# A change to a kernel

A Trainium2 kernel in Tile for eight cores. Each change is traced through the code before it is run; then its result is given, and at the end why.

## The inputs

From the reference program:

~~~python
D_MODEL = 1024
BATCH = 1
SEQ = 512
DEPTH = 2
CTX_LEN = 256
GRID_W = 64
MIX_WIDTH = D_MODEL
GLA_HEADS = 4
GLA_DV = MIX_WIDTH // 2 // GLA_HEADS
GLA_DK = GLA_DV // 2
GLA_RANK = 16
GLA_TAU = 16.0
GLA_CHUNK = 64
GLA_K_W = GLA_HEADS * GLA_DK
GLA_V_W = GLA_HEADS * GLA_DV
FOURIER_GROUPS = 4
FOURIER_WIDTH = MIX_WIDTH // 4
CONV_GROUPS = 4
CONV_WIDTH = MIX_WIDTH - GLA_V_W - FOURIER_WIDTH
CONV_K = 3
FFN_HIDDEN = -(-8 * D_MODEL // (3 * 256)) * 256
RMS_EPS = 1e-6
N_MOD = 6
STATE_COLS = GLA_K_W + GLA_V_W + 2 * GLA_RANK
IN_COLS = STATE_COLS + GLA_K_W + GLA_V_W + FOURIER_WIDTH + 3 * CONV_WIDTH
STATE_SPLITS = [GLA_K_W, GLA_K_W + GLA_V_W, GLA_K_W + GLA_V_W + GLA_RANK]
kernel_name = "hybrid_gla_fourier_conv_dit_block"
_drawn_inputs = setup_float32
def setup_float32(seed: int = 0) -> dict:
    key = jax.random.key(0)
    ks = jax.random.split(key, 24)
    f32 = jnp.float32
    D = D_MODEL
    def nrm(k, shape, scale):
        return jax.random.normal(k, shape, f32) * scale
    def gain(k, shape):
        return 1.0 + 0.05 * jax.random.normal(k, shape, f32)
    return {
        "x": nrm(ks[0], (BATCH, SEQ, D), 1.0),
        "c": nrm(ks[1], (BATCH, D), 1.0),
        "ctx": nrm(ks[2], (BATCH, CTX_LEN, D), 1.0),
        "c_ctx": nrm(ks[3], (D,), 1.0),
        "w_mod": nrm(ks[4], (DEPTH, D, N_MOD * D), 0.5 * D ** -0.5),
        "b_mod": nrm(ks[5], (DEPTH, N_MOD * D), 0.02),
        "g_mix_pre": gain(ks[6], (DEPTH, D)),
        "g_mix_post": gain(ks[7], (DEPTH, D)),
        "g_ffn_pre": gain(ks[8], (DEPTH, D)),
        "g_ffn_post": gain(ks[9], (DEPTH, D)),
        "w_in": nrm(ks[10], (DEPTH, D, IN_COLS), D ** -0.5),
        "w_dec_f": nrm(ks[11], (DEPTH, GLA_RANK, GLA_K_W), GLA_RANK ** -0.5),
        "b_dec_f": nrm(ks[12], (DEPTH, GLA_K_W), 0.1),
        "w_dec_b": nrm(ks[13], (DEPTH, GLA_RANK, GLA_K_W), GLA_RANK ** -0.5),
        "b_dec_b": nrm(ks[14], (DEPTH, GLA_K_W), 0.1),
        "gla_norm_w": gain(ks[15], (DEPTH, GLA_V_W)),
        "conv_w": nrm(ks[16], (DEPTH, CONV_K, CONV_WIDTH), CONV_K ** -0.5),
        "conv_b": nrm(ks[17], (DEPTH, CONV_WIDTH), 0.02),
        "w_out": nrm(ks[18], (DEPTH, MIX_WIDTH, D), MIX_WIDTH ** -0.5),
        "w_ffn_in": nrm(ks[19], (DEPTH, D, 2 * FFN_HIDDEN), D ** -0.5),
        "w_ffn_out": nrm(ks[20], (DEPTH, FFN_HIDDEN, D), FFN_HIDDEN ** -0.5),
    }
def setup_float32(seed=0):
    import zlib
    import numpy as np
    out = dict(_drawn_inputs(seed))
    spreads = {}
    factors = {'ctx': 2.79,
     'c_ctx': 4.06,
     'g_mix_post': 3.214,
     'g_ffn_post': 3.18,
     'b_dec_f': 4.914,
     'b_dec_b': 4.862,
     'gla_norm_w': 5.357,
     'conv_b': 8.0}
    for name, (base, spread) in spreads.items():
        noise = np.random.default_rng([zlib.crc32(name.encode()), seed]).standard_normal(out[name].shape)
        drawn = base * np.exp(spread * noise) if base else spread * noise
        out[name] = __import__('jax').numpy.asarray(drawn.astype(out[name].dtype))
    for name, factor in factors.items():
        out[name] = (out[name] * factor).astype(out[name].dtype)
    return out
def setup_inputs():
    return {k: jnp.asarray(v).astype(jnp.bfloat16) for k, v in setup_float32(0).items()}
~~~

## The kernel

This version passes the check below. Parts that the changes do not touch are left out, as marked.

~~~python
import math
from contextlib import nullcontext
import numpy as np
import ml_dtypes
import concourse.bass as bass
from concourse import mybir
from concourse.kernels.custom_comms.mesh import tile_mesh_einops_device
DT = mybir.dt
BF = DT.bfloat16
F32 = DT.float32
AF = mybir.ActivationFunctionType
OP = mybir.AluOpType
GROUPS = [list(range(8))]
ALL = ("core_a", "core_b", "hbm")
HEAD = ("core_a", "core_b")
EPS = 1e-6
KT = 8
NS = 22
def input_shard_spec():
    return {
        "x": (None, ALL, None),
        "ctx": (None, ALL, None),
        "w_dec_f": (None, None, HEAD),
        "b_dec_f": (None, HEAD),
        "w_dec_b": (None, None, HEAD),
        "b_dec_b": (None, HEAD),
        "conv_w": (None, None, ALL),
        "conv_b": (None, ALL),
    }
def _consts():
    p = np.arange(128)
    j, i = p[:, None], p[None, :]
    same = (j // 64) == (i // 64)
    jc, ic = j % 64, i % 64
    parts = {}
    parts["ident"] = np.eye(128)
    parts["ones"] = np.full((128, 128), 1.0 / 1024)
    parts["blk32"] = ((j // 32) == (i // 32)) / 128.0
    e = np.zeros((128, 128))
    e[0] = np.asarray(EPS, ml_dtypes.bfloat16).astype(float)
    e[1] = EPS - e[0]
    parts["eps"] = e
    parts["one"] = np.ones((128, 96))
    s = -1.0 / 16.0
    parts["mid_f"] = same * ((jc <= ic) * 1.0 - (jc <= 31)) * s
    parts["mid_b"] = same * ((jc >= ic) * 1.0 - (jc >= 32)) * s
    parts["cum_f"] = same * (jc <= ic) * s
    parts["cum_b"] = same * (jc >= ic) * s
    parts["rem_f"] = same * (jc > ic) * s
    parts["rem_b"] = same * (jc < ic) * s
    parts["msk_f"] = same * (jc <= ic) * 1.0
    parts["msk_b"] = same * (jc >= ic) * 1.0
    ev = (p < 64) * s
    od = (p >= 64) * s
    parts["ind_f"] = np.stack([ev, od], 1)
    parts["ind_b"] = np.stack([od, ev], 1)
    f = np.arange(256)
    m = np.zeros((128, 4, 256))
    for a in range(4):
        col = 32 * (p // 16) + 4 * (p % 8) + a
        same_g = (col[:, None] // 64) == (f[None, :] // 64)
        ang = 2 * np.pi * ((col % 64)[:, None] * (f % 64)[None, :] % 64) / 64
        m[:, a, :] = same_g * np.where(((p // 8) % 2 == 0)[:, None], np.cos(ang), -np.sin(ang))
    parts["dftc"] = m.reshape(128, 1024)
    off, cols, o = {}, [], 0
    for k, v in parts.items():
        off[k] = (o, v.shape[1])
        o += v.shape[1]
        cols.append(v)
    return np.concatenate(cols, 1).astype(ml_dtypes.bfloat16), off
def _dft512():
    n = np.arange(512)
    ang = 2 * np.pi * ((n[:, None] * n[None, :]) % 512) / 512
    t = np.stack([np.cos(ang), np.sin(ang)])
    t = t.reshape(2, 4, 128, 512).transpose(2, 0, 1, 3).reshape(128, 4096)
    return t.astype(ml_dtypes.bfloat16)
def _pos():
    n, dim, gw = 512, 1024, 64
    row = np.repeat(np.arange(n // gw), gw).astype(np.float32)
    col = np.tile(np.arange(gw), n // gw).astype(np.float32)
    q = dim // 4
    fr = (1.0 / (10000.0 ** (np.arange(q, dtype=np.float32) / q))).astype(np.float32)
    def enc(v):
        a = (v[:, None] * fr[None, :]).astype(np.float32)
        return np.concatenate([np.sin(a), np.cos(a)], -1)
    pe = np.concatenate([enc(row), enc(col)], -1).astype(np.float32)
    return np.ascontiguousarray(pe.reshape(8, 64, 8, 128).transpose(0, 3, 2, 1)).reshape(8, 128, 512)
def kernel(tc, ins, outs):
    nc = tc.nc
    out = outs[0]
    cst_np, coff = _consts()
    cst_d = nc.inline_tensor(cst_np, name="cst_tab")
    dft_d = nc.inline_tensor(_dft512(), name="dft_tab")
    pos_d = nc.inline_tensor(_pos(), name="pos_tab")
    V, S, T, G = nc.vector, nc.scalar, nc.tensor, nc.gpsimd
    def dma(o, i):
        nc.sync.dma_start(out=o, in_=i)
    with tc.sbuf_pool(name="sb", bufs=1) as sb, tc.sbuf_pool(name="wk", bufs=1) as wk, tc.psum_pool(
        name="ps", bufs=8
    ) as psp:
        def ps(shape, dtype=F32):
            return psp.tile(shape, dtype, name="pst", tag="ps")
        NCST = cst_np.shape[1]
        NC0 = coff["mid_f"][0]
        cst = sb.tile([128, NCST], BF, name="cst")
        dma(cst[:, 0:NC0], cst_d[:, 0:NC0])
        def C(nm):
            o, w = coff[nm]
            return cst[:, o : o + w]
        pid = nc.sync.partition_id()
        wm1 = [sb.tile([128, KT, 256], BF, name="wm1", tag="wm1"), None]
        wm2 = [sb.tile([128, KT, 512], BF, name="wm2", tag="wm2"), None]
        sent = []
        def coll(o, i, **kw):
            with tc.issue_after(sent[-1]) if sent else nullcontext():
                tile_mesh_einops_device(tc, o, i, replica_groups=GROUPS, stream=f"s{len(sent) % 8}", **kw)
            sent.append(
                next(
                    i
                    for i in reversed(nc.cur_bb.bb.instructions)
                    if isinstance(i, mybir.InstRemoteDMABroadcastHostgenTriggerAnt)
                )
            )
        hist, gates = [], []
        def after(d, i, why):
            tc.add_manual_dep(
                d.ins,
                i.ins.name,
                mybir.DependencyInfo(mybir.DependencyClass.Sync, mybir.DependencyReason.DATA),
                reason=why,
            )
        def gate(i):
            gates.append(i)
        def tdma(o, i, depth=3):
            d = nc.sync.dma_start(out=o, in_=i)
            if len(hist) >= depth:
                after(d, hist[-depth], "bound the weight loads in flight")
            while gates:
                after(d, gates.pop(), "keep the weight loads behind the exchanges")
            tc.keep_in_program_order(d)
            hist.append(d)
        def small(o, i):
            tc.keep_in_program_order(nc.sync.dma_start(out=o, in_=i))
        def load_mod1(l):
            for h in range(2):
                tdma(
                    wm1[l][:, 4 * h : 4 * h + 4, :],
                    ins["w_mod"][l, 512 * h : 512 * h + 512, bass.ds(pid * 256, 256)].rearrange(
                        "(k p) c -> p k c", p=128
                    ),
                )
        def load_mod2(l):
            for h in range(4):
                tdma(
                    wm2[l][:, 2 * h : 2 * h + 2, :],
                    ins["w_mod"][l, 256 * h : 256 * h + 256, bass.ds(2048 + pid * 512, 512)].rearrange(
                        "(k p) c -> p k c", p=128
                    ),
                )
        rows2 = sb.tile([16, 128], BF, name="rows2")
        rowsb = sb.tile([96, 128], BF, name="rowsb")
        nc.scalar.dma_start(out=rows2[0:8, :], in_=ins["c"][0, :].rearrange("(k p) -> k p", p=128))
        nc.scalar.dma_start(out=rows2[8:16, :], in_=ins["c_ctx"][:].rearrange("(k p) -> k p", p=128))
        G.dma_start(out=rowsb[:, :], in_=ins["b_mod"][:, :].rearrange("l (q p) -> (l q) p", p=128))
        load_mod1(0)
        xt = sb.tile([96, 1024], BF, name="xt", tag="xt")
        nc.scalar.dma_start(out=xt[32:96, :], in_=ins["x"][0, :, :])
        nc.scalar.dma_start(out=xt[0:32, :], in_=ins["ctx"][0, :, :])
        S.preload_act_table_set("exp_and_others")
        pos = wk.tile([128, KT, 64], F32, name="pos", tag="big_x", bufs=2)
        dma(pos[:], pos_d[bass.ds(pid, 1), :, :].rearrange("o p (k t) -> (o p) k t", k=KT))
        rows = sb.tile([64, 128], BF, name="rows")
        rowsc = sb.tile([8, 32], BF, name="rowsc")
        gnw = sb.tile([128, 2, 4], BF, name="gnw")
        def load_small():
            for n, nm in enumerate(("g_mix_pre", "g_mix_post", "g_ffn_pre", "g_ffn_post")):
                G.dma_start(out=rows[16 * n : 16 * n + 16, :], in_=ins[nm][:, :].rearrange("l (k p) -> (l k) p", p=128))
        def load_conv():
            for l in range(2):
                small(rowsc[4 * l : 4 * l + 3, :], ins["conv_w"][l, :, :])
                small(rowsc[4 * l + 3 : 4 * l + 4, :], ins["conv_b"][l : l + 1, :])
        load_small()
        wA = [sb.tile([128, KT, 224], BF, name=f"wA{l}") for l in range(2)]
        wC = [sb.tile([128, KT, 128], BF, name=f"wC{l}") for l in range(2)]
        wRt = sb.tile([128, KT, 512], BF, name="wR")
        wR = [wRt, wRt]
        wOt = sb.tile([128, KT, 1024], BF, name="wO", tag="wO")
        wO = [wOt, wOt]
        wFt = sb.tile([128, KT, 704], BF, name="wF")
        wF = [wFt, wFt]
        w2t = sb.tile([128, NS, 1024], BF, name="w2")
        w2 = [w2t, w2t]
        wdec = [sb.tile([33, 128], BF, name=f"wdec{l}") for l in range(2)]
        for l in range(2):
            V.memset(wdec[l][0:32, :], 0.0)
        dft = sb.tile([128, 2, 4, 512], BF, name="dft")
        def load_in(l):
            w = ins["w_in"]
            hd = pid // 2
            def src(o, n):
                return w[l, :, bass.ds(o, n)].rearrange("(k p) c -> p k c", p=128)
            tdma(wC[l][:, :, 32:64], w[l, :, 768:800].rearrange("(k p) c -> p k c", p=128), 5)
            small(wdec[l][0:16, 0:64], ins["w_dec_f"][l, :, :])
            small(wdec[l][16:32, 64:128], ins["w_dec_b"][l, :, :])
            small(wdec[l][32:33, 0:64], ins["b_dec_f"][l : l + 1, :])
            small(wdec[l][32:33, 64:128], ins["b_dec_b"][l : l + 1, :])
            tdma(wC[l][:, :, 0:32], src(1824 + pid * 32, 32), 5)
            tdma(wC[l][:, :, 64:96], src(2080 + pid * 32, 32), 5)
            tdma(wC[l][:, :, 96:128], src(2336 + pid * 32, 32), 5)
            tdma(wA[l][:, :, 32:96], src(256 + pid * 64, 64), 5)
            tdma(wA[l][:, :, 96:160], src(hd * 64, 64), 5)
            tdma(wA[l][:, :, 0:32], src(1568 + pid * 32, 32), 5)
            tdma(wA[l][:, :, 160:224], src(800 + hd * 64, 64), 5)
        def load_r(l):
            for hh in range(4):
                tdma(
                    wR[l][:, 2 * hh : 2 * hh + 2, :],
                    ins["w_in"][l, 256 * hh : 256 * hh + 256, 1056:1568].rearrange("(k p) c -> p k c", p=128),
                )
        def load_dft(part):
            dd = dft_d[:, :].rearrange("p (a k n) -> p a k n", a=2, k=4)
            for a in (part,):
                for h in range(2):
                    tdma(dft[:, a, 2 * h : 2 * h + 2, :], dd[:, a, 2 * h : 2 * h + 2, :])
        def load_out(l):
            w = ins["w_out"]
            for h in range(2):
                hs = slice(512 * h, 512 * h + 512)
                tdma(wO[l][:, 6:8, hs], w[l, 768:1024, hs].rearrange("(q a) n -> q a n", a=2))
                tdma(wO[l][:, 4:6, hs], w[l, 512:768, hs].rearrange("(j p) n -> p j n", p=128))
            g = w[l, 0:512, :].rearrange("(q a) n -> q a n", a=4)
            for a in range(4):
                tdma(wO[l][:, a, :], g[:, a, :])
        FB = ((0, 128), (128, 128), (256, 96))
        def load_ffn(l):
            w = ins["w_ffn_in"]
            for k in range(0, KT, 4):
                for h in range(2):
                    tdma(
                        wF[l][:, k : k + 4, 352 * h : 352 * h + 352],
                        w[l, 128 * k : 128 * k + 512, bass.ds(2816 * h + pid * 352, 352)].rearrange(
                            "(k p) c -> p k c", p=128
                        ),
                    )
        def load_ffn2(l, js):
            w = ins["w_ffn_out"][l, :, :].rearrange("(R f) n -> R f n", R=8)
            for j in js:
                i, a = j // 8, j % 8
                b, n = FB[i]
                sv = w[:, b : b + n, :].rearrange("R (p a) n -> R p a n", p=16)
                tdma(w2[l][:, j, :], sv[:, :, a, :])
        load_in(0)
        load_conv()
        for l in range(2):
            small(gnw[:, l, :], ins["gla_norm_w"][l, :].rearrange("(q a) -> q a", a=4))
        NC1 = coff["dftc"][0]
        tdma(cst[:, NC0:NC1], cst_d[:, NC0:NC1])
        ident = C("ident")
        rp2 = ps([128, 16], BF)
        T.transpose(rp2[:], rows2[:], ident[0:16, 0:16])
        par2 = sb.tile([128, 16], F32, name="par2")
        V.tensor_copy(par2[:], rp2[:])
        bmod = sb.tile([128, 96], F32, name="bmod")
        e0 = sb.tile([128, 16], F32, name="e0")
        S.activation(e0[:], par2[:], AF.Tanh, scale=0.5)
        V.tensor_scalar(e0[:], e0[:], 0.5, 0.5, OP.mult, OP.add)
        sc = sb.tile([128, 2, KT], BF, name="sc")
        V.tensor_mul(sc[:].rearrange("p a k -> p (a k)"), e0[:], par2[:])
        par = sb.tile([128, 64], F32, name="par")
        cpar = sb.tile([32, 8], F32, name="cpar")
        def gain_params():
            rb = ps([128, 96], BF)
            T.transpose(rb[:], rowsb[:], ident[0:96, 0:96])
            V.tensor_copy(bmod[:], rb[:])
            rp = ps([128, 64], BF)
            T.transpose(rp[:], rows[0:64, :], ident[0:64, 0:64])
            V.tensor_copy(par[:], rp[:])
        def conv_params():
            rp = ps([32, 8], BF)
            T.transpose(rp[:], rowsc[:, :], ident[0:8, 0:8])
            V.tensor_copy(cpar[:], rp[:])
        res = sb.tile([128, KT, 96], F32, name="res")
        Hs = sb.tile([128, NS, 96], BF, name="Hs")
        hJ = sb.tile([128, KT, 96], BF, name="h")
        streams = {}
        for nm, tl, lo in (("c", 32, 0), ("x", 64, 32)):
            st = dict(nm=nm, tl=tl, lo=lo, T=8 * tl, nt=tl // 16, nch=tl // 8, si=1 if nm == "c" else 0)
            streams[nm] = st
            st["lra"] = sb.tile([33, 8 * tl], BF, name=f"lra_{nm}")
            ns = st["nch"] + (1 if nm == "c" else 0)
            st["ns"] = ns
            st["vblk"] = sb.tile([128, st["nt"], 128], BF, name=f"vblk_{nm}")
            st["d0"] = sb.tile([128, 64, ns], F32, name=f"d0_{nm}")
            st["h"] = hJ[:, :, lo : lo + tl]
        Yc = sb.tile([128, 2, 96], BF, name="Yc")
        Yf = sb.tile([128, 4, 96], BF, name="Yf")
        Yo = sb.tile([128, 4, 96], BF, name="Yo")
        sr = sb.tile([128, 4, 96], BF, name="sr")
        zero = sb.tile([128, 64], BF, name="zero")
        c, x = streams["c"], streams["x"]
        gC = dict(nm="c", lo=0, tl=32, parts=[c])
        gX = dict(nm="x", lo=32, tl=64, parts=[x])
        gJ = dict(nm="j", lo=0, tl=96, parts=[c, x])
        lnexp = [False]
        coef = [{}, {}]
        modt = [sb.tile([128, 48, 2], F32, name=f"modt{l}") for l in range(2)]
        def mod_part(l, parts, later=False):
            nqs = [(2, 4)[p] for p in parts]
            nt_ = sum(nqs)
            mp = ps([128, nt_, 2])
            q0 = 0
            for p, nq in zip(parts, nqs):
                w = (wm1, wm2)[p][l]
                for q in range(nq):
                    for k in range(KT):
                        T.matmul(
                            mp[:, q0 + q, :],
                            w[:, k, 128 * q : 128 * q + 128],
                            sc[:, :, k],
                            start=(k == 0),
                            stop=(k == KT - 1),
                        )
                q0 += nq
            def send():
                ml = sb.tile([128, nt_ * 2], F32, name=f"ml{l}{parts[0]}")
                V.tensor_copy(ml[:], mp[:].rearrange("p q c -> p (q c)"))
                mg = sb.tile([128, 8, nt_ * 2], F32, name=f"mg{l}{parts[0]}")
                coll(mg[:], ml[:], repeat="R p f -> S p R f")
                return lambda: add(mg)
            def add(mg):
# ... lines 331 to 344 left out
        def coefs(l, sub, what):
            m = modt[l]
            b = 24 * sub
            for si in (1, 0):
                if what == "pre":
                    A = sb.tile([128, KT], F32, name=f"cA{l}{si}{sub}")
# ... lines 351 to 354 left out
                else:
                    Gt = sb.tile([128, KT], F32, name=f"cG{l}{si}{sub}")
# ... lines 357 to 359 left out
        def over_t(ap, ks, tl):
            a = ap[:, ks]
            return a.unsqueeze(2).to_broadcast([128, a.shape[1], tl])
        def over_k(ap, ks):
            return ap.unsqueeze(1).to_broadcast([128, ks.stop - ks.start, ap.shape[1]])
        def halves(g):
            return (slice(0, 8),) if g["nm"] == "c" else (slice(0, 4), slice(4, 8))
        def big(g, nm):
            t = "c" if g["nm"] == "c" else "x"
            return wk.tile([128, KT, g["tl"]], BF, name=f"{nm}_{g['nm']}", tag=f"norm_{t}", bufs=2 if t == "c" else 4)
        def rsqrt(out, m, tl, nm):
            s = math.sqrt(0.375)
            y = wk.tile([128, tl], DT.int32, name=f"ry_{nm}")
            V.tensor_scalar(y[:], m.bitcast(DT.int32), -0.5, 1597463007.0, OP.mult, OP.add)
            yf = y[:].bitcast(F32)
            t = wk.tile([128, tl], F32, name=f"rt_{nm}")
            V.tensor_tensor(t[:], m, yf, OP.mult)
            V.scalar_tensor_tensor(t[:], t[:], s, yf, OP.mult, OP.mult)
            V.scalar_tensor_tensor(t[:], t[:], -1.25 / s, t[:], OP.add, OP.mult)
            V.scalar_tensor_tensor(out, t[:], 1.875, yf, OP.add, OP.mult)
        def rstd(sp, g, nm="rstd"):
            tl = g["tl"]
            r = wk.tile([128, tl], BF, name=f"{nm}_{g['nm']}")
            if lnexp[0]:
                t = wk.tile([128, tl], F32, name=f"ln_{g['nm']}")
                S.activation(t[:], sp[:], AF.Ln)
                S.activation(r[:], t[:], AF.Exp, scale=-0.5)
            else:
                rsqrt(r[:], sp[:], tl, g["nm"])
            return r
        def ln_exp(on):
            lnexp[0] = on
            if on:
                S.preload_act_table_set("natural_log_exp_and_others")
        def mean_sq(g, srcs):
            tl = g["tl"]
            sp = ps([128, tl])
            T.matmul(sp[:], C("eps")[0:2, :], C("one")[0:2, 0:tl], start=True, stop=False)
            sq = wk.tile([128, KT, tl], BF, name=f"sq_{g['nm']}", tag="sq_c" if g["nm"] == "c" else "sq_x")
            k0 = 0
            for src, n in srcs:
                S.activation(sq[:, k0 : k0 + n, :], src, AF.Square)
                for k in range(k0, k0 + n):
                    T.matmul(sp[:], C("ones"), sq[:, k, :], start=False, stop=(k == KT - 1))
                k0 += n
            return sp
        def cols(g, st):
            return slice(st["lo"] - g["lo"], st["lo"] - g["lo"] + st["tl"])
        def resv(g, ks=slice(0, 8)):
            return res[:, ks, g["lo"] : g["lo"] + g["tl"]]
        def post(g, l, sub, ysrc, last=None):
            ys = big(g, "ys")
            n = KT // len(ysrc)
            for i, y in enumerate(ysrc):
                ks = slice(n * i, n * i + n)
                for st in g["parts"]:
                    cs = cols(g, st)
                    V.tensor_tensor(
                        ys[:, ks, cs], y[:, :, cs], over_t(coef[l][st["si"], sub, "G"], ks, st["tl"]), OP.mult
                    )
            sp = mean_sq(g, [(y[:], n) for y in ysrc])
# ... lines 421 to 428 left out
        Dq = sb.tile([128, 96], F32, name="Dq")
        def scaled_res(g, l, sub):
            xs = big(g, "xs")
            for ks in halves(g):
                for st in g["parts"]:
                    cs = cols(g, st)
                    V.tensor_tensor(
                        xs[:, ks, cs], res[:, ks, st["lo"] : st["lo"] + st["tl"]],
                        over_t(coef[l][st["si"], sub, "A"], ks, st["tl"]), OP.mult,
                    )
            return xs
        def post_pre(g, l, sub, ysrc, nl, nsub, xs):
# ... lines 441 to 444 left out
            for ks, y in zip(hv, ysrc):
                for st in g["parts"]:
                    cs = cols(g, st)
                    V.tensor_tensor(
                        ys[:, ks, cs], y[:, :, cs], over_t(coef[l][st["si"], sub, "G"], ks, st["tl"]), OP.mult
                    )
            sp, spB, spC = ps([128, tl]), ps([128, tl]), ps([128, tl])
            T.matmul(sp[:], C("eps")[0:2, :], C("one")[0:2, 0:tl], start=True, stop=False)
            sq, q2 = [wk.tile([128, KT, tl], BF, name=f"{n}_{nm}", tag=n) for n in ("sq_x", "sqg")]
# ... lines 454 to 463 left out
            def gain(ks, st):
                cs = cols(g, st)
                V.tensor_tensor(
                    ya[:, ks, cs], ys[:, ks, cs], over_t(coef[nl][st["si"], nsub, "A"], ks, st["tl"]), OP.mult
                )
            for ks in hv:
# ... lines 470 to 473 left out
            def fold(ks):
                V.tensor_tensor(ya[:, ks, :], ya[:, ks, :], over_k(r[:], ks), OP.mult)
                yield
                V.tensor_tensor(xs[:, ks, :], xs[:, ks, :], ya[:, ks, :], OP.add)
                yield
            a = wk.tile([128, tl], F32, name=f"dq_{nm}")
# ... lines 480 to 490 left out
            for st in g["parts"]:
                cs = cols(g, st)
                st["H"] = sb.tile([128, KT, 8, st["tl"]], BF, name=f"H_{st['nm']}")
                for q, ks in enumerate(halves(st)):
                    V.tensor_tensor(xs[:, ks, cs], xs[:, ks, cs], over_k(r2[:, cs], ks), OP.mult)
                    st["hi"] = V.tensor_tensor(
                        st["h"][:, ks, :], xs[:, ks, cs], over_t(coef[nl][st["si"], nsub, "B"], ks, st["tl"]), OP.add
                    )
                    send_h(st, q, ks)
# ... lines 500 to 503 left out
        def pre_stats(g):
            return mean_sq(g, [(resv(g, ks), ks.stop - ks.start) for ks in halves(g)])
        def send_h(st, q, ks):
            hi = st["h"][:, ks, :]
            coll(
                st["H"][:, ks, :, :], hi, repeat="R p k t -> S p k R t")
        def a2a(dst, src, a):
            coll(dst, src, rearrange="R (p a) S t -> S (R p) a t", sizes={"a": a})
        def conv_taps(st, l):
            nm, Tn, t3s = st["nm"], st["T"], st["t3s"]
            z = wk.tile([32, Tn], BF, name=f"z_{nm}")
            ac = wk.tile([32, Tn], BF, name=f"ac_{nm}")
            cw = 4 * l
            V.tensor_tensor(z[:], t3s[64:96, :], t3s[96:128, :], OP.mult)
            V.tensor_scalar(ac[:], z[:], cpar[:, cw + 1 : cw + 2], cpar[:, cw + 3 : cw + 4], OP.mult, OP.add)
            V.scalar_tensor_tensor(
                ac[:, 1:Tn], z[:, 0 : Tn - 1], cpar[:, cw : cw + 1], ac[:, 1:Tn], OP.mult, OP.add
            )
            st["conv"] = z, ac
        def conv_out(st, l):
            nm, Tn, tl, t3s = st["nm"], st["T"], st["tl"], st["t3s"]
            z, ac = st["conv"]
            cw = 4 * l
            P2 = sb.tile([32, 8, tl], BF, name=f"P2_{nm}")
            V.scalar_tensor_tensor(
                ac[:, 0 : Tn - 1], z[:, 1:Tn], cpar[:, cw + 2 : cw + 3], ac[:, 0 : Tn - 1], OP.mult, OP.add
            )
            V.tensor_tensor(P2[:].rearrange("p S t -> p (S t)"), ac[:], t3s[0:32, :], OP.mult)
            a2a(Yc[:, :, st["lo"] : st["lo"] + tl], P2[:], 2)
        def mixer(st, l, state_only, started=None):
            nm, tl, Tn, nt, nch, ns = st["nm"], st["tl"], st["T"], st["nt"], st["nch"], st["ns"]
            H = st["H"]
            rpt = 128 // tl
            vblk = st["vblk"]
            def hk(k):
                return H[:, k, :, :]
            wid = 128 if state_only else 160
            v0 = wid - 128
            tk = wk.tile([128, nt, wid], BF, name=f"tk_{nm}")
# ... lines 543 to 570 left out
            lg = wk.tile([128, nt, 128], BF, name=f"lg_{nm}")
            S.activation(lg[:], gp[:], AF.Softplus, scale=-1.0)
            yield
            if not state_only:
                t3s = wk.tile([128, Tn], BF, name=f"t3s_{nm}")
# ... lines 576 to 583 left out
            def keys():
                p_ = ps([128, Tn])
                for k in range(KT):
                    T.matmul(p_[:], wA[l][:, k, 96:224], hk(k), start=(k == 0), stop=(k == KT - 1))
                ks, qs = [wk.tile([128, Tn], BF, name=f"kq{i}_{nm}") for i in range(2)]
                S.activation(ks[0:64, :], p_[0:64, :], AF.Copy)
                S.activation(qs[64:128, :], p_[64:128, :], AF.Copy, scale=0.125)
                V.tensor_copy(ks[64:128, :], ks[0:64, :])
                V.tensor_copy(qs[0:64, :], qs[64:128, :])
                kq.extend((ks, qs))
# ... lines 594 to 597 left out
            for m in range(nt):
                for d, nmd in enumerate(("rem_f", "rem_b")):
                    T.matmul(
                        ul[:, m, 64 * d : 64 * d + 64], C(nmd), lg[:, m, 64 * d : 64 * d + 64], start=True, stop=True
# ... lines 602 to 607 left out
            e4 = wk.tile([128, nt, 2, 64], BF, name=f"e4_{nm}")
# ... lines 609 to 617 left out
            Sd = wk.tile([128, 64, ns], BF, name=f"S_{nm}")
            def intra():
                for nmm, scales in (("mid", (1.0, -1.0)), ("cum", (1.0,))):
                    gm = ps([128, Tn])
                    for m in range(nt):
                        for d, dn in enumerate("fb"):
                            T.matmul(
                                gm[64 * d : 64 * d + 64, 128 * m : 128 * m + 128],
# ... lines 626 to 630 left out
                    for sc_ in scales:
                        e = wk.tile([128, Tn], BF, name=f"ex{len(es)}_{nm}")
# ... lines 633 to 651 left out
            def scan():
                (ds,) = dss
                V.tensor_tensor_scan(
                    Sd[:].rearrange("p v s -> p (v s)"),
                    st["d0"][:].rearrange("p v s -> p (v s)"),
                    ds[:].rearrange("p v s -> p (v s)"),
                    0.0,
                    OP.mult,
                    OP.add,
                )
                if nm == "c":
                    st["sfin"] = Sd[:, :, ns - 1]
            def weighted():
                qp, kn, qg = es
                ks, qs = kq
                V.tensor_tensor(qp[:], qp[:], qs[:], OP.mult)
                V.tensor_tensor(kn[:], kn[:], ks[:], OP.mult)
                V.tensor_tensor(qg[:], qg[:], qs[:], OP.mult)
# ... lines 670 to 685 left out
            for d, dn in enumerate("fb"):
                sp = ps([128, nt, 128])
                for m in range(nt):
                    cs = slice(128 * m, 128 * m + 128)
                    T.matmul(
                        sp[:, m, :],
                        kn[64 * d : 64 * d + 64, cs],
                        qp[64 * d : 64 * d + 64, cs],
                        start=True,
                        stop=True,
                    )
                P_ = wk.tile([128, nt, 128], BF, name=f"P{d}_{nm}")
# ... lines 698 to 700 left out
            P1 = sb.tile([128, 8, tl], BF, name=f"P1_{nm}")
# ... lines 702 to 718 left out
            for m in range(nt):
                cs = slice(128 * m, 128 * m + 128)
                vm = tk[:, m, 32:96]
                for d in range(2):
                    T.matmul(op_[:, cs], vm, Ps[d][:, m, :], start=(m == 0 and d == 0), stop=False)
            for n in range(nch):
                c2 = slice(64 * n, 64 * n + 64)
                T.matmul(ob_[:, c2], Sd[64:128, :, nch - 1 - n], qg[64:128, c2], start=True, stop=True)
            obs = wk.tile([64, Tn], F32, name=f"obs_{nm}", tag="big_c" if nm == "c" else "big_x", bufs=2)
# ... lines 728 to 734 left out
        def gate_r(g, l):
            nm, tl = g["nm"], g["tl"]
            own = slice(g["lo"], g["lo"] + tl)
            rs = wk.tile([128, 4, 96], BF, name="rs")[:, :, own]
# ... lines 739 to 752 left out
            sg = wk.tile([128, 4, 96], BF, name="sg")[:, :, own]
# ... lines 754 to 761 left out
            e = wk.tile([128, 4, 96], F32, name="re")[:, :, own]
# ... lines 763 to 769 left out
        class Acc:
            def __init__(self, g, nslot, w, rhs):
                self.g, self.n, self.w, self.rhs, self.seen = g, nslot, w, rhs, 0
                self.ys = [ps([128, ks.stop - ks.start, g["tl"]]) for ks in halves(g)]
            def add(self, part):
                for ks, y in zip(halves(self.g), self.ys):
                    for o in range(ks.start, ks.stop):
                        for n, k in enumerate(part):
                            T.matmul(
                                y[:, o - ks.start, :],
                                self.w[:, k, 128 * o : 128 * o + 128],
                                self.rhs(k),
                                start=(self.seen + n == 0 and o == ks.start),
                                stop=(self.seen + n == self.n - 1 and o == ks.stop - 1),
                            )
                self.seen += len(part)
        def mix_out(g, l, ysrc):
# ... lines 787 to 798 left out
            yf = wk.tile([128, 2, tl], BF, name=f"yf_{nm}")
            V.tensor_copy(yf[:], fp[:])
            sq = wk.tile([128, 4, 96], BF, name="osq")[:, :, 0:tl]
            S.activation(sq, Yo[:, :, own], AF.Square)
            yield
            yg = wk.tile([128, 4, 96], BF, name="yg")[:, :, 0:tl]
            def rhs(k):
                return yg[:, k, :] if k < 4 else yf[:, k - 4, :] if k < 6 else Yc[:, k - 6, own]
            acc = Acc(g, 8, wO[l], rhs)
            ysrc[:] = acc.ys
            acc.add([4, 5])
# ... lines 810 to 820 left out
        def ffn_in(st, l, started=None):
            nm, tl, Tn = st["nm"], st["tl"], st["T"]
            H = st["H"]
            for i, M in enumerate((128, 128, 96)):
                if nm == "c":
                    both = ps([M, 2, Tn])
                    pa, pu = both[:, 0, :], both[:, 1, :]
                else:
                    pa, pu = ps([M, Tn])[:], ps([M, Tn])[:]
                for p_, base in ((pa, 0), (pu, 352)):
                    for k in range(KT):
                        mmi = T.matmul(
                            p_,
                            wF[l][:, k, base + 128 * i : base + 128 * i + M],
                            H[:, k, :, :],
                            start=(k == 0),
                            stop=(k == KT - 1),
                        )
                if i == 0 and started:
                    started(mmi)
                yield
                e = wk.tile([M, Tn], F32, name=f"fe_{nm}", tag=f"big_{nm}", bufs=2)
                S.activation(e[:], pa, AF.Tanh, scale=0.5)
                V.scalar_tensor_tensor(e[:], e[:], 1.0, pa, OP.add, OP.mult)
                hp = sb.tile([M, 8, tl], BF, name=f"hp{i}_{nm}")
                V.scalar_tensor_tensor(
                    hp[:].rearrange("p S t -> p (S t)"), pu, 0.5, e[:], OP.mult, OP.mult
                )
                coll(
                Hs[:, 8 * i : 8 * i + M // 16, st["lo"] : st["lo"] + tl], hp[:],
                    rearrange="R (p a) S t -> S (R p) a t", sizes={"p": 16})
                yield
        def ffn_acc(g, l):
            return Acc(g, NS, w2[l], lambda k: Hs[:, k, g["lo"] : g["lo"] + g["tl"]])
        HP = [list(range(8)), list(range(8, 16)), list(range(16, 22))]
        def warm(n, rhs=None):
            w = ps([128, 512])
            for _ in range(n):
                T.matmul(w[:], ident, dft[:, 0, 0, :] if rhs is None else rhs, start=True, stop=True)
        def run():
            xtp = ps([128, KT, 96], BF)
            for k in range(KT):
                T.transpose(xtp[:, k, :], xt[:, 128 * k : 128 * k + 128], ident[0:96, 0:96])
            add0 = mod_part(0, [0])
            with tc.issue_after(sent[-1]):
                for st in (c, x):
                    G.memset(st["lra"][32:33, :], 1.0)
                    G.memset(st["vblk"][:], 0.0)
                    G.memset(st["d0"][:], 0.0)
                G.memset(zero[:], 0.0)
            V.tensor_copy(res[:, :, 0:32], xtp[:, :, 0:32])
            ln_exp(True)
            spc = pre_stats(gC)
            V.tensor_add(res[:, :, 32:96], xtp[:, :, 32:96], pos[:])
            spx = pre_stats(gX)
            def scaled(g, sp):
                r = rstd(sp, g)
                o = big(g, "xs")
                for ks in halves(g):
                    V.tensor_tensor(o[:, ks, :], resv(g, ks), over_k(r[:], ks), OP.mult)
                return o
            def send_first(st, o):
                st["H"] = sb.tile([128, KT, 8, st["tl"]], BF, name=f"H_{st['nm']}")
                for q, ks in enumerate(halves(st)):
                    V.tensor_tensor(o[:, ks, :], o[:, ks, :], over_t(coef[0][st["si"], 0, "A"], ks, st["tl"]), OP.mult)
                    st["hi"] = V.tensor_tensor(
                        st["h"][:, ks, :], o[:, ks, :], over_t(coef[0][st["si"], 0, "B"], ks, st["tl"]), OP.add
                    )
                    send_h(st, q, ks)
            oc = scaled(gC, spc)
            gain_params()
            add0()
            coefs(0, 0, "pre")
            send_first(c, oc)
            ox = scaled(gX, spx)
            S.preload_act_table_set("softplus")
            warm(7, wm1[0][:, 0:2, :])
            send_first(x, ox)
            for g, sp in ((gC, spc), (gX, spx)):
                V.tensor_copy(Dq[:, g["lo"] : g["lo"] + g["tl"]], sp[:])
            lnexp[0] = False
            gate(x["hi"])
            load_mod2(0)
            load_dft(0)
            load_dft(1)
            tdma(cst[:, NC1:NCST], cst_d[:, NC1:NCST])
            load_r(0)
            load_out(0)
            mc, mx = mixer(c, 0, False), mixer(x, 0, False)
            def go(*seq):
                for m in seq:
                    next(m)
            conv_params()
            go(mc, mc, mc)
            conv_taps(c, 0)
            go(mx)
            conv_out(c, 0)
            S.preload_act_table_set("exp_and_others")
            go(mx, mc, mx, mc)
            conv_taps(x, 0)
            go(mx, mx, mx, mc, mc)
            add1 = mod_part(0, [1])
            silu = gate_r(gJ, 0)
            next(silu)
            go(mx, mc)
            x["scan"]()
            go(mc, mx, mc)
            conv_out(x, 0)
            go(mx)
            ln_exp(True)
            next(silu)
            next(silu)
            gate(x["last"])
            wm1[1] = sb.tile([128, KT, 256], BF, name="wm1", tag="wm1")
            load_mod1(1)
            wm2[1] = sb.tile([128, KT, 512], BF, name="wm2", tag="wm2")
            load_mod2(1)
            load_ffn(0)
            yj = []
            oj = mix_out(gJ, 0, yj)
            next(oj)
            add1()
            for sub in range(2):
                coefs(0, sub, "post")
            coefs(0, 1, "pre")
            xj = scaled_res(gJ, 0, 1)
            next(silu)
            next(oj)
            next(oj)
            pj = post_pre(gJ, 0, 0, yj, 0, 1, xj)
            next(pj)
            send_mod = mod_part(1, [0, 1], later=True)
            warm(15)
            fc = ffn_in(c, 0)
            next(pj)
            gate(x["hi"])
            load_ffn2(0, range(NS))
            load_in(1)
            load_r(1)
            next(fc)
            add2 = send_mod()
            for _ in range(5):
                next(fc)
            fx = ffn_in(x, 0)
            add2()
            for sub in range(2):
                coefs(1, sub, "pre")
                coefs(1, sub, "post")
            for _ in fx:
                pass
            ln_exp(True)
            xj = scaled_res(gJ, 1, 0)
            acc = ffn_acc(gJ, 0)
            for p in HP:
                acc.add(p)
            pj = post_pre(gJ, 0, 1, acc.ys, 1, 0, xj)
            next(pj)
            warm(13)
            next(pj)
            S.preload_act_table_set("softplus")
            silu1 = gate_r(gX, 1)
            next(silu1)
            next(silu1)
            xx = scaled_res(gX, 1, 1)
            def loads_1(i):
                gate(i)
                load_out(1)
                load_ffn(1)
                load_ffn2(1, range(3))
            mc, mx = mixer(c, 1, True), mixer(x, 1, False, loads_1)
            go(mc, mc, mx)
            S.preload_act_table_set("exp_and_others")
            lnexp[0] = False
            go(mx, mc, mx, mc)
            conv_taps(x, 1)
            next(silu1)
            go(mx, mx, mx)
            warm(5)
            go(mx)
            x["scan"]()
            go(mx)
            conv_out(x, 1)
            next(silu1)
            go(mx)
            warm(4)
            gate(x["last"])
            load_ffn2(1, range(3, 11))
            ln_exp(True)
            yx = []
            ox = mix_out(gX, 1, yx)
            next(ox)
            next(ox)
            next(ox)
            px = post_pre(gX, 1, 0, yx, 1, 1, xx)
            next(px)
            warm(18)
            next(px)
            gate(x["hi"])
            load_ffn2(1, range(11, NS))
            S.preload_act_table_set("exp_and_others")
            for _ in ffn_in(x, 1):
                pass
            ln_exp(True)
            acc = ffn_acc(gX, 1)
            for p in HP:
                acc.add(p)
            xb = sb.tile([128, KT, 64], BF, name="xb")
            px = post(gX, 1, 1, acc.ys, xb)
            next(px)
            next(px)
            xo = sb.tile([64, 1024], BF, name="xo", tag="xt")
            og = sb.tile([64, 2, 8, 512], BF, name="og", tag="wO")
            for q in range(2):
                cs = slice(512 * q, 512 * q + 512)
                tp = ps([64, 512], BF)
                for k in range(4):
                    T.transpose(tp[:, 128 * k : 128 * k + 128], xb[:, 4 * q + k, :], ident)
                S.activation(xo[:, cs], tp[:], AF.Copy)
                coll(
                og[:, q], xo[:, cs], repeat="R t f -> S t R f")
                dma(out[0, :, cs].rearrange("(R t) f -> t R f", t=64), og[:, q])
        ET = mybir.EngineType
        with tc.manual_schedule(engines={ET.PE, ET.DVE, ET.Activation}):
            run()
~~~

## The check

Each version is built for the chip and then run in the instruction-level simulator with its race detector on. The run must end, and the outputs must be finite and agree with the reference within bounds. A version can fail by a data race, a semaphore race, a deadlock, NaN or inf, wrong values, a read of memory that it has not written, or a refusal by the build. The simulator fills memory that was never written with NaN and refuses most reads of bytes that still belong to an earlier tile. Tile gives a tile its slot at its first write; tiles of one tag take their slots in the order in which the code first writes them, while other ready work may be reordered; a deadlock over slots is found when the kernel is built. The race detector takes semaphore waits and drains, with what follows from them, as order. Queue order serves between TensorE's matmuls and transposes, except in the row-tile case below; on another engine it does not order a compute instruction's write after an earlier compute instruction's read, whatever the distance. It also counts as data races, when nothing orders them, two engines on one PSUM bank and 32-partition quadrant, reads included; two matmuls from different row tiles of one tiling mode into one bank and quadrant; and two Pool instructions in which different Q7 cores both read or both write the same 16 partitions, the cores being counted from each operand's start partition. A wait on an engine's compute instruction covers its earlier compute instructions. Most reads of SBUF or PSUM bytes last written under another tensor's name are refused, padding included.

## Change 1, to the kernel above

~~~diff
--- before.py
+++ after.py
@@ -4,6 +4,7 @@
 import ml_dtypes
 import concourse.bass as bass
 from concourse import mybir
+from concourse.libnrt import PhysicalAddress, get_dma_mask_from_physical, logical_to_physical_core_id
 from concourse.kernels.custom_comms.mesh import tile_mesh_einops_device
 DT = mybir.dt
 BF = DT.bfloat16
@@ -121,6 +122,22 @@
                     if isinstance(i, mybir.InstRemoteDMABroadcastHostgenTriggerAnt)
                 )
             )
+        def to_first(o, q, i):
+            with tc.collective(replica_groups=GROUPS, shared_outs=[o[:, q]], sems=1, stream=f"s{q}") as tcc:
+                (recv,) = tcc.sems
+                for arm in tc.SwitchCoreId([mybir.EngineType.Pool]):
+                    r = arm.logical % 8
+                    first, *_ = phys = [
+                        logical_to_physical_core_id(arm.logical - r + s, arm.node_id_4, trn_type="TRN2")
+                        for s in range(8)
+                    ]
+                    to = PhysicalAddress.from_phys(first)
+                    masks = [get_dma_mask_from_physical(p, first) for p in phys]
+                    tcc.remote_dma(
+                        o[:, q, r, :], i, remote_sem=recv, pid=to.pnc, routing_id=to.rid, dma_engine_mask=masks[r]
+                    )
+                    if r == 0:
+                        tcc.wait_inc(recv, sum(bin(m).count("1") for m in masks), acquire=[o[:, q]])
         hist, gates = [], []
         def after(d, i, why):
             tc.add_manual_dep(
@@ -1036,8 +1053,7 @@
                 for k in range(4):
                     T.transpose(tp[:, 128 * k : 128 * k + 128], xb[:, 4 * q + k, :], ident)
                 S.activation(xo[:, cs], tp[:], AF.Copy)
-                coll(
-                og[:, q], xo[:, cs], repeat="R t f -> S t R f")
+                to_first(og, q, xo[:, cs])
                 dma(out[0, :, cs].rearrange("(R t) f -> t R f", t=64), og[:, q])
         ET = mybir.EngineType
         with tc.manual_schedule(engines={ET.PE, ET.DVE, ET.Activation}):
~~~

### Trace

1. The diff, hunk by hunk.
   - Hunk 1 imports `PhysicalAddress`, `get_dma_mask_from_physical` and `logical_to_physical_core_id`. It touches no memory.
   - Hunk 2 adds `to_first(o, q, i)`: one collective with one semaphore `recv`, a stream `s{q}`, a switch over core ids on Pool, one `remote_dma` per arm into `o[:, q, r, :]`, and a `wait_inc` in the arm with `r == 0` only.
   - Hunk 3 replaces the final `coll(og[:, q], xo[:, cs], repeat="R t f -> S t R f")` with `to_first(og, q, xo[:, cs])`. The store `dma(out[0, :, cs]..., og[:, q])` keeps its text. Buffers: `xo` (tag `xt`) and `og` (tag `wO`). No PSUM bank changes.

2. Shapes and operands of the new transfer. `og` is `[64, 2, 8, 512]` BF, so `o[:, q, r, :]` is `[64, 512]`. `xo[:, cs]` is `[64, 512]` BF, with `cs` 0:512 for q=0 and 512:1024 for q=1. Source and destination have the same partitions, width and dtype, and both lie in SBUF, which DMA may touch. For r = 0, 3 and 7 at q=0 the byte ranges per partition are 0..1023, 3072..4095 and 7168..8191; at q=1 they are shifted by 8192. They are disjoint and end at 16384, the size of `og`. This closes for shape, overlap and bounds.

3. Core arithmetic. `r = arm.logical % 8`, and `arm.logical - r + s` for s in 0..7 names the eight cores of the group. For logical 0 the base is 0; for logical 5, r = 5 and the base is again 0; for logical 7 likewise. `first` is the physical id of core 0 in each arm, so all eight arms send to core 0, core 0's own arm among them. The destination row block is r, which the store reads as `"(R t) f -> t R f"` with t = 64: block r lands in token rows 64r..64r+63, as before. On core 0 the placement is right.

4. Can core 0's wait be met by the wrong increments? `sems=1` gives one `recv` per call, and the wait asks for `sum(bin(m).count("1") for m in masks)`. Eight senders each use `dma_engine_mask=masks[r]`. The Trainium skill says each participating DMA engine's last descriptor is a strongly ordered +1 on the semaphore, landing after that engine's data, and that only the full count means everything has landed. A sum over all eight masks is a full count if each mask bit gives one increment; the printed lines are consistent with that. The two calls, q=0 and q=1, open separate collectives with their own `recv`. No mixing shows in these lines.

5. Does a sender write into core 0's `og` while `wO` is still being read there? `og` shares tag `wO`, one buffer, with `wOt`, last read by `mix_out(gX, 1, yx)`. The collective names `shared_outs=[o[:, q]]`, which declares the remote destination. Moreover, a sender reaches this point only after `acc = ffn_acc(gX, 1)` has consumed `Hs`, which needs core 0's own `hp` exchanges, sent from `ffn_in(x, 1)`; core 0's `H` for that came from `post_pre`, which used the output of `mix_out`. So core 0's matmuls over `wO` precede its contribution to every sender's data. This suspicion closes by data flow.

6. The dropped `issue_after` and `sent.append`. `coll` used `sent[-1]` to queue its triggers. After hunk 3 no later `coll` exists, so nothing reads the missing entry. Streams `s0` and `s1` were also used by earlier exchanges; how a stream is reused is not printed, and nothing is rested on it.

7. `xo` as source: `S.activation(xo[:, cs], tp[:], AF.Copy)` writes it under its own name before the send, and the second half is a different column range. The send of q=0 therefore reads columns 0:512 while ScalarE may write 512:1024. No conflict.

8. Now cores 1 to 7. Who writes `og` there? The former `coll` had an `S` axis in its destination, `"R t f -> S t R f"`, so every receiving core S got all eight blocks R. In the new function every arm uses `pid=to.pnc, routing_id=to.rid` with `to` made from `first`. Core 3's arm sends to core 0; core 0's arm sends to core 0; no arm names core 3. Thus for q=0 and q=1 the count of writes into core 3's `og` is zero, against eight blocks per q before.

9. Who reads `og` there? `dma(out[0, :, cs].rearrange("(R t) f -> t R f", t=64), og[:, q])` stands outside the `SwitchCoreId` arms and under no condition on the core. `dma` is `nc.sync.dma_start`, issued on SP of each core. Core 3 therefore reads 64 partitions × 8192 bytes of `og` for q=0, and again for q=1. Is there a line that restricts it to core 0? The `if r == 0` covers only the `wait_inc`; the store is after the call returns. None restricts it.

10. What do those bytes hold on core 3? `og` has `tag="wO"` in pool `sb` with `bufs=1`, so it takes the slot of `wOt`, `[128, 8, 1024]` BF = 16384 bytes per partition, exactly the 2×8×512×2 = 16384 bytes of `og`. Their last writer is `load_out(1)`, through `tdma(wO[l]...)`, under the name of `wO`. The declaration in `shared_outs` can satisfy the build's ordering, since it names `og[:, q]` as an output, but it moves no bytes on core 3. So the store there reads bytes last written under another tensor's name, which the check refuses. Were such a read let through, core 3's `out` would be layer 1's output-projection weights, finite and wrong.

11. Could this instead show as a race or a hang? On cores 1 to 7 no access under `og`'s name other than the store exists, and the earlier accesses to these bytes as `wO` are ordered before it by the reuse of the slot, so nothing races with it, and without a `wait_inc` there nothing waits for ever. On core 0 the acquire covers `o[:, q]` before the store.

12. Weighing. Core 0's path looks sound: eight disjoint blocks, a full count, ordered reuse of the slot. On the seven other cores the unconditioned store reads `og`, whose only writers target core 0, on every schedule. The expected first failure is the refusal of that read, in the q=0 store; wrong values on those cores would be the fallback. The remaining doubt is whether the simulator treats the declared shared output as written on cores that receive nothing and compares only core 0.

Verdict before the run: it reads memory that it has not written, or goes out of bounds (chance of passing: 16 in 100).

### Result

The version read memory that it had not written, or went out of bounds.

~~~text
concourse.bass_interp.WorkerFailure: Worker process crashed during simulation: 2 (exit code 1), 3 (exit code 1), 5 (exit code 1), 6 (exit code 1), 7 (exit code 1), 8 (exit code 1)
Worker 2 raised RuntimeError: Attempt to read data for sbuf tensor og_2493 (id: 216) accessed memory that's potentially conflicting with
- wO_134 (line 204, id: 21)
(The other workers' errors are in this exception's `raised`, and on stderr.)
~~~

## Trying a fix

Step 10 found this fault, on steps 8 and 9: `og_2493` is read in the bytes of `wO_134`, last written by `load_out(1)`, on cores nobody sends to. The store must be confined to core 0, the only receiver; refilling `og` elsewhere would undo the change.

~~~diff
--- before.py
+++ after.py
@@ -1055,5 +1055,7 @@
                 S.activation(xo[:, cs], tp[:], AF.Copy)
                 to_first(og, q, xo[:, cs])
-                dma(out[0, :, cs].rearrange("(R t) f -> t R f", t=64), og[:, q])
+                for arm in tc.SwitchCoreId([mybir.EngineType.Pool]):
+                    if arm.logical % 8 == 0:
+                        G.dma_start(out=out[0, :, cs].rearrange("(R t) f -> t R f", t=64), in_=og[:, q])
         ET = mybir.EngineType
         with tc.manual_schedule(engines={ET.PE, ET.DVE, ET.Activation}):
~~~

Only core 0 then reads `og`, after the first switch's join, where the read still waits for the announced count. Pool on core 0 may hold there before the q=1 sends, but the q=0 sends of the peers do not need those, so no cycle forms. The risks are a Pool DMA in a second switch, and a check that also examines `out` on the other seven cores, which stays unwritten there. Chance of passing: 69 in 100.

The patched version passed the check.

The run confirms that confining the store to core 0 removes the fault; the patched version was not run on a chip. This cures it and keeps the change, but `out` stays unwritten on seven cores and core 0's Pool may hold before its q=1 sends. The store also moves from SP to Pool, the engine that the switch names. The try's "refilling `og` elsewhere would undo the change" is false: a local fill restores no send.

## Why change 1 failed

The check's rule decides: most reads of bytes last written under another tile's name are refused, this store's among them. It bites because nothing writes `og` on seven cores; as `og` and `wOt` share one slot, its bytes there are still those of `wO`. Before the change `coll` filled all eight blocks on each receiver, so the unconditioned store was safe everywhere.

On a chip the same store would copy stale weights to `out` on seven cores, with core 0 correct by the code; harm only if those copies are used (not run).

The trace in hindsight. The forecast was right, by the true cause: steps 8 to 10 decided it. Step 11's "without a `wait_inc` there nothing waits for ever" gives the wrong reason: after the join a dependent waits for the largest count over the arms, and the join pads the others up to it, so the store does not hang. Its outcome stands. Step 4's count rested on the guess that each mask bit gives one increment; the patched version keeps that wait, and its run ended and passed, which bears the count out. The message lists six workers and prints one error; that seven cores make the read follows from the code. The result settles step 12's first doubt: the declared shared output is not counted as written on cores that receive nothing. The pass with `out` unwritten on seven cores likely settles the second, which outputs are compared.

To carry over. When an exchange that delivered to every core is narrowed to one receiver, check each read of its destination that still runs on all cores, and whether those bytes were written there under that tile's name.
